# A change to a kernel

A Trainium2 kernel in raw Bass. Each change is traced through the code before it is run; then its result is given, and at the end why.

## The inputs

From the reference program:

~~~python
D_MODEL = 1024
BATCH = 1
SEQ = 1024
DEPTH = 1
HEAD_DIM = 64
RWKV_HEADS = 8
RWKV_WIDTH = RWKV_HEADS * HEAD_DIM
DECAY_LORA = 32
AAA_LORA = 32
ATTN_HEADS = 8
ATTN_WIDTH = ATTN_HEADS * HEAD_DIM
MIX_WIDTH = RWKV_WIDTH + ATTN_WIDTH
Q_RANK = 256
KV_RANK = 128
IDX_HEADS = 4
IDX_DIM = 64
TOPK_MAX = 256
Q_BLOCK = 128
NORM_EPS = 1e-6
LN_EPS = 1e-5
GN_EPS = 64e-5
SHIFT_SIZES = [RWKV_WIDTH, RWKV_WIDTH, RWKV_WIDTH, DECAY_LORA, AAA_LORA]
SHIFT_COLS = sum(SHIFT_SIZES)
IN_SIZES = [SHIFT_COLS, RWKV_WIDTH, Q_RANK, KV_RANK, IDX_DIM, IDX_HEADS, ATTN_WIDTH]
IN_COLS = sum(IN_SIZES)
SHIFT_SPLITS = np.cumsum(SHIFT_SIZES)[:-1].tolist()
IN_SPLITS = np.cumsum(IN_SIZES)[:-1].tolist()
DEPTH_2 = 2
MLA_HEADS = 4
QK_NOPE = 128
QK_ROPE = 64
V_HEAD = 128
Q_RANK_2 = 384
KV_RANK_2 = 256
ROPE_THETA = 10000.0
HG_HEADS = 4
HG_KEY = 128
HG_VAL = 128
HG_CHUNK = 64
MLA_WIDTH = MLA_HEADS * V_HEAD
HG_WIDTH = HG_HEADS * HG_VAL
HG_FDIM = HG_HEADS * HG_KEY
DENSE_FF = 2816
def setup_inputs(seed=0):
    out = dict(first_inputs(seed))
    for name, value in second_inputs(seed + 1).items():
        if name != "x":
            out[name + "_2"] = value
    return out
def setup_inputs(seed=0):
    import zlib
    import numpy as np
    out = dict(_drawn_inputs(seed))
    spreads = {}
    factors = {'k_k': 3.022,
     'kv_norm_g': 3.813,
     'kidx_g': 3.337,
     'kidx_b': 4.185,
     'q_a_norm_2': 4.445,
     'kv_a_norm_2': 3.872,
     'hg_lower_bounds_2': 6.107,
     'hg_out_norm_2': 4.143,
     'ffn_norm_2': 2.842}
    for name, (base, spread) in spreads.items():
        noise = np.random.default_rng([zlib.crc32(name.encode()), seed]).standard_normal(out[name].shape)
        drawn = base * np.exp(spread * noise) if base else spread * noise
        out[name] = __import__('jax').numpy.asarray(drawn.astype(out[name].dtype))
    for name, factor in factors.items():
        out[name] = (out[name] * factor).astype(out[name].dtype)
    return out
~~~

## The kernel

This version passes the check below. Parts that the changes do not touch are left out, as marked.

~~~python
import math
from contextlib import ExitStack
import numpy as np
import concourse.bass as bass
from concourse import mybir
F32 = mybir.dt.float32
F32R = mybir.dt.float32r
I32 = mybir.dt.int32
U32 = mybir.dt.uint32
ALU = mybir.AluOpType
ACT = mybir.ActivationFunctionType
AX = mybir.AxisListType.X
T = 1024
D = 1024
P = 128
NT = T // P
KD = D // P
HALF = 512
NEG = -1.0e30
TAKEN = -3.0e38
CH = 64
NCH = T // CH
# ... lines 23 to 25 left out
SLOTS = 256
NEXP = 8
# ... lines 28 to 30 left out
NPASS = (2 * T - NEXP) // ROOM + NEXP
# ... lines 32 to 51 left out
    def __init__(self, eng, sem, base=0):
        self.eng, self.sem, self.base, self.n = eng, sem, base, 0
# ... lines 54 to 57 left out
class Core:
# ... lines 59 to 64 left out
    def settle(self, eng):
        eng.sem_inc(self.passed, 1)
# ... lines 67 to 70 left out
        o, _ = VEC[name]
# ... lines 72 to 78 left out
    def sem(self, name):
        s = self.nc.alloc_semaphore(f"{self.name}_{name}")
        self.sems.append(s)
        return s
# ... lines 83 to 93 left out
def pairs(eng, count, body, first=0):
    lo, hi = first // 2, count // 2
    if hi - lo > 1:
        with eng.Fori(lo, hi, 1) as i:
            for u in range(2):
                body(2 * i + u, u, i)
    else:
        for i in range(lo, hi):
            for u in range(2):
                body(2 * i + u, u, i)
    if count % 2 and count > first:
        body(count - 1, 0, count // 2)
def load_constants(core):
    nc, d = core.nc, core.dram
    st = Stage(core, "const")
# ... lines 109 to 111 left out
        def _(sp):
            sp.dma_start(core.cst[:, :], d["constants"]).then_inc(loaded, 16)
            sp.dma_start(core.vec[:, :], d["vectors"]).then_inc(loaded, 16)
            sp.wait_ge(loaded, 32)
    st.end()
def norm_transpose(core, name, x, xT, gain, source, out=None, room=None, router=None, moves=()):
    nc = core.nc
    st = Stage(core, name)
# ... lines 120 to 128 left out
    gain_in, summed, mean, root, inverse = (st.sem(x) for x in ("gain_in", "summed", "mean", "root", "inverse"))
    scaled, turned, rounded, placed = (st.sem(x) for x in ("scaled", "turned", "rounded", "placed"))
# ... lines 131 to 228 left out
def gemm_t(core, name, weights, count, kb, xT, dest, first=0, func=ACT.Copy):
    nc = core.nc
    st = Stage(core, name)
# ... lines 232 to 234 left out
    with nc.Block(name) as block:
        @block.sync
        def _(sp):
            def load(n, u):
                src = weights[first + n] if isinstance(n, int) else \
                    weights[bass.ds(n + first, 1)].rearrange("a p n -> p (a n)")
                sp.dma_start(w[:, u, :], src).then_inc(loaded[u], 16)
            for n in range(min(2, count)):
                load(n, n)
            def ahead(n, u, i):
                sp.wait_ge(product, n - 1)
                load(n, u)
            pairs(sp, count, ahead, first=2)
        @block.tensor
        def _(pe):
            def one(n, u, i):
                pe.wait_ge(loaded[u], (i + 1) * 16)
                pe.wait_ge(psum_free, n + 1)
                for k in range(kb):
                    for h in range(2):
                        last = nc.tensor.matmul(core.ps[:, 2 * u + h, :], w[:, u, k * P:(k + 1) * P],
                                                xT[:, k, h * HALF:(h + 1) * HALF], start=(k == 0), stop=(k == kb - 1))
                last.then_inc(product, 1)
            pairs(pe, count, one)
        @block.scalar
        def _(act):
            act.sem_inc(psum_free, 2)
            def one(n, u, i):
                act.wait_ge(product, n + 1)
                nc.scalar.activation(dest(n), core.ps[:, 2 * u:2 * u + 2, :].rearrange("p a n -> p (a n)"),
                                     func).then_inc(psum_free, 1)
            pairs(act, count, one)
    st.end()
def projections(core, name, weights, xT, segments):
    nc = core.nc
    st = Stage(core, name)
    raw = st.sb("raw", [P, 2, KD * P])
# ... lines 272 to 291 left out
    with nc.Block(name) as block:
        @block.sync
        def _(sp):
            def load(n, u):
                src = weights[n] if isinstance(n, int) else weights[bass.ds(n, 1)].rearrange("a p n -> p (a n)")
                sp.dma_start(raw[:, u, :], src).then_inc(loaded[u], 16)
            for n in range(min(2, total)):
                load(n, n)
            def ahead(n, u, i):
                sp.wait_ge(split, n - 1)
                load(n, u)
            pairs(sp, total, ahead, first=2)
# ... lines 304 to 345 left out
        def _(dve):
            def split_block(n, u):
                dve.wait_ge(rounded, n + 1)
                nc.vector.tensor_tensor(low[:, u, :], raw[:, u, :], high[:, u, :].bitcast(F32), ALU.subtract).then_inc(split, 1)
            pairs(dve, total, lambda n, u, i: split_block(n, u))
    st.end()
def rwkv_operands(core, big, small, decay_end, bonus, rate, cum):
    nc, d = core.nc, core.dram
    st = Stage(core, "operands")
# ... lines 355 to 367 left out
     bounded, inverse, spreaded, turned, unit, products, heads, removed, decayed, grown) = (
        st.sem(x) for x in ("loaded", "zeroed", "ones", "scaled", "step", "own_scaled", "own_step", "keyed", "squared", "lowrank", "lora",
                            "gates", "scanned", "eased", "keys", "lengths", "rooted", "bounded", "inverse", "spread", "turned", "unit",
                            "products", "heads", "removed", "decayed", "grown"))
    with nc.Block("operands") as block:
        @block.sync
        def _(sp):
            sp.dma_start(up[:, 0, :], d["w_up"]).then_inc(loaded, 16)
            sp.dma_start(up[:, 1, :], d["a_up"]).then_inc(loaded, 16)
            sp.wait_ge(loaded, 32)
        @block.gpsimd
        def _(pool):
            nc.gpsimd.memset(bonus[:, :, 0:1], 0.0).then_inc(zeroed, 1)
            for j in range(4):
                pool.wait_ge(eased, j + 1)
                pool.wait_ge(unit, j + 1)
                nc.gpsimd.tensor_tensor(A[:, j, :], A[:, j, :], KK[:, j, :], ALU.mult).then_inc(removed, 1)
# ... lines 385 to 439 left out
        def _(pe):
            pe.wait_ge(loaded, 32)
            pe.wait_ge(lowr, 2)
            for j in range(4):
                if j >= 2:
                    pe.wait_ge(gates, 2 * (j - 1))
                for h in range(2):
                    for m in range(2):
                        rows = slice(32 * m, 32 * m + 32)
# ... lines 449 to 539 left out
def rwkv_chunks(core, big, decay_end, moves):
    nc = core.nc
    st = Stage(core, "chunks")
# ... lines 543 to 558 left out
    q_ready, q_copied, upd_ready, updated = ([st.sem(f"{x}{g}") for g in range(2)] for x in ("q_ready", "q_copied", "upd_ready", "updated"))
# ... lines 560 to 579 left out
    with nc.Block("chunks") as block:
        @block.sync
        def _(sp):
            for to, source in moves:
                sp.dma_start(to, source).then_inc(fetched_beside, 16)
            sp.wait_ge(fetched_beside, 16 * len(moves))
# ... lines 586 to 611 left out
        def _(pe):
# ... lines 613 to 616 left out
            def body(p, n, m, u):
# ... lines 618 to 651 left out
                def products(b):
# ... lines 653 to 841 left out
    st = Stage(core, "rwkv_out")
# ... lines 843 to 852 left out
        st.sem(x) for x in ("loaded", "sums", "centred", "squared", "counted", "meanvar", "rooted", "inverse", "spread", "turned",
                            "scaled", "added", "up", "up_done", "latent_made", "latent_done", "absorbed", "absorb_done"))
    with nc.Block("rwkv_out") as block:
        @block.sync
        def _(sp):
            sp.dma_start(down[:, :, :], d["spill_down"][:, 0:2, :]).then_inc(loaded, 16)
            for n in range(4):
                sp.dma_start(w_uq[:, n, :], d["w_uq"][n]).then_inc(loaded, 16)
            sp.dma_start(latent_T, d["spill_down"][:, 2, :]).then_inc(loaded, 16)
            sp.dma_start(w_uk[:, :, :], d["w_uk"]).then_inc(loaded, 16)
            sp.dma_start(w_uv[:, :, :], d["w_uv"]).then_inc(loaded, 16)
            sp.wait_ge(loaded, 16 * 8)
# ... lines 865 to 978 left out
    st = Stage(core, name)
# ... lines 980 to 983 left out
    mean_ready, centred_done, squared, sums, meansq, rooted, inverse, spreaded, turned, d_link = (
        st.sem(x) for x in ("mean_ready", "centred", "squared", "sums", "meansq", "rooted", "inverse", "spread", "turned", "d_link"))
# ... lines 986 to 1016 left out
        def _(act):
            for i, g in enumerate(groups):
                if g[4]:
                    act.wait_ge(centred_done, 1)
                for b in g[0]:
                    nc.scalar.activation(sq[:, b, :], x[:, b, :], ACT.Square).then_inc(squared, 1)
            for i, g in enumerate(groups):
                act.wait_ge(meansq, i + 1)
                nc.scalar.activation(stat[:, 1, i, :], stat[:, 0, i, :], ACT.Sqrt).then_inc(rooted, 1)
                act.wait_ge(inverse, i + 1)
                nc.scalar.activation(spread[i], stat[:, 2, i, :].unsqueeze(2).to_broadcast([P, NT, P]), ACT.Copy).then_inc(spreaded, 1)
# ... lines 1028 to 1061 left out
    st = Stage(core, name)
    turned, free = st.sem("turned"), st.sem("free")
# ... lines 1064 to 1066 left out
        def _(pe):
            for n, g in enumerate(groups):
                if n >= 2:
                    pe.wait_ge(free, n - 1)
                for m, (_, src) in enumerate(g):
                    last = nc.tensor.transpose(core.ps[:, n % 2, m * P:(m + 1) * P], src, core.c("eye"))
                last.then_inc(turned, 1)
        @block.scalar
        def _(act):
            for n, g in enumerate(groups):
                act.wait_ge(turned, n + 1)
                for m, (dst, _) in enumerate(g):
                    last = nc.scalar.activation(dst, core.ps[:, n % 2, m * P:m * P + dst.shape[1]], ACT.Copy)
                last.then_inc(free, 1)
# ... lines 1081 to 1085 left out
def projections_and_keys(core, name, weights, first, xT, segments, idxT, keysT, weight, masks, relu, seen, order, buf):
    nc = core.nc
    st = Stage(core, name)
    raw = st.sb("raw", [P, 2, KD * P])
# ... lines 1090 to 1118 left out
    with nc.Block(name) as block:
        @block.sync
        def _(sp):
            for n in range(N):
                if n >= 2:
                    sp.wait_ge(split, n - 1)
                sp.dma_start(raw[:, n % 2, :], weights[first + n]).then_inc(loaded[n % 2], 16)
# ... lines 1126 to 1194 left out
        def _(pool):
            for n in range(N):
                u = n % 2
                pool.wait_ge(rounded, n + 1)
                if n >= 2:
                    pool.wait_ge(product, n - 1)
                if n >= 1 and spread(n) > spread(n - 1) + 1:
                    pool.wait_ge(compared, WIDE * (spread(n - 1) + 2))
                nc.gpsimd.tensor_tensor(low[:, u, :], raw[:, u, :], high[:, u, :].bitcast(F32), ALU.subtract).then_inc(split, 1)
        @block.vector
        def _(dve):
# ... lines 1206 to 1230 left out
            value = level[:, :].bitcast(F32)
# ... lines 1232 to 1274 left out
def attention(core, name, heads, scores, values, masks, scale, outT, fill=False, moves=()):
    nc = core.nc
    st = Stage(core, name)
    masked_s = st.sb("masked", [P, 2, T])
# ... lines 1279 to 1286 left out
    with nc.Block(name) as block:
# ... lines 1288 to 1290 left out
            def _(sp):
                for to, source in moves:
                    sp.dma_start(to, source).then_inc(moved, 16)
                sp.wait_ge(moved, 16 * len(moves))
        if fill:
            blank = st.sb("blank", [P, D])
            blanked, filled = st.sem("blanked"), st.sem("filled")
            @block.gpsimd
            def _(pool):
                nc.gpsimd.memset(blank[:, :], 0.0).then_inc(blanked, 1)
            @block.sync
            def _(sp):
                sp.wait_ge(blanked, 1)
                for j in range(NPASS):
                    sp.dma_start(core.dram["y_slot"][j * ROOM:(j + 1) * ROOM, :].rearrange("(b p) n -> p b n", b=3),
                                 blank[0:ROOM // 3, :].unsqueeze(1).to_broadcast([ROOM // 3, 3, D])).then_inc(filled, 16)
                sp.wait_ge(filled, 16 * NPASS)
# ... lines 1308 to 1384 left out
def pair_products(core, name, dst, units, gate=None, scale=1.0, rows=P):
    nc = core.nc
    st = Stage(core, name)
# ... lines 1388 to 1390 left out
        def _(pe):
            for n, parts in enumerate(units):
                if n >= 4:
                    pe.wait_ge(free, n - 3)
                for h in range(2):
                    for m, (w, x) in enumerate(parts):
                        last = nc.tensor.matmul(core.ps[0:rows, 2 * (n % 4) + h, :], w, x[:, h * HALF:(h + 1) * HALF],
                                                start=(m == 0), stop=(m == len(parts) - 1))
                last.then_inc(product, 1)
# ... lines 1400 to 1403 left out
            def _(act):
                for n in range(len(units)):
                    act.wait_ge(product, n + 1)
                    nc.scalar.activation(dst(n), ps(n), ACT.Copy, scale=scale).then_inc(free, 1)
        else:
            @block.vector
            def _(dve):
                for n in range(len(units)):
                    dve.wait_ge(product, n + 1)
                    nc.vector.tensor_tensor(dst(n), ps(n), gate(n), ALU.mult).then_inc(free, 1)
# ... lines 1414 to 1416 left out
    st = Stage(core, name)
# ... lines 1418 to 1420 left out
        def _(sp):
            for dst, src in moves:
                sp.dma_start(dst, src).then_inc(loaded, 16)
            sp.wait_ge(loaded, 16 * len(moves))
    st.end()
def product_and_norm(core, name, xT, weights, source, gain_row, normed, out=None, router=False):
    nc = core.nc
    st = Stage(core, name)
# ... lines 1429 to 1431 left out
    raw = st.sb("raw", [P, 2, HALF])
# ... lines 1433 to 1439 left out
    rows = None if out is None else st.sb("rows", [P, 2, D])
# ... lines 1441 to 1444 left out
    router_in, turned, copied, scored = (st.sem(n) for n in ("router_in", "turned", "copied", "scored"))
# ... lines 1446 to 1448 left out
    (xin, gain_in, rounded, split, used, product, added, summed, eased, mean, root, inverse, scaled, written) = (
        st.sem(n) for n in ("xin", "gain_in", "rounded", "split", "used", "product", "added", "summed", "eased", "mean", "root",
                            "inverse", "scaled", "written"))
# ... lines 1452 to 1594 left out
def lift_and_norm(core, name, w_q, w_k, w_v, down, queries, keys, values, key_rope, table, oT, gain, gated, sq):
    nc = core.nc
    st = Stage(core, name)
    units = [(w_k[n], (3, 4)) for n in range(4)] + [(w_q[n], (0, 1, 2)) for n in range(8)]
    U = len(units)
    raw = st.sb("raw", [P, 2, 3 * P])
# ... lines 1601 to 1616 left out
     v_made, v_placed, squared, sums, gated_done, meansq, rooted, inverse, spreaded, turned, normed) = (
        st.sem(x) for x in ("loaded_v", "rounded", "split", "x_rounded", "x_split", "product", "freed_a", "freed_d", "key_scaled",
                            "key_made", "key_placed", "v_rounded", "v_split", "v_made", "v_placed", "squared", "sums", "gated",
                            "meansq", "rooted", "inverse", "spread", "turned", "normed"))
    with nc.Block(name) as block:
        @block.sync
        def _(sp):
            for n in range(U):
                if n >= 2:
                    sp.wait_ge(split, n - 1)
                sp.dma_start(raw[:, n % 2, 0:size(n)], units[n][0]).then_inc(loaded[n % 2], 16)
                if n == 3:
                    sp.dma_start(raw_v[:, :, :], w_v.rearrange("(k p) n -> p k n", p=P)).then_inc(loaded_v, 16)
        @block.tensor
        def _(pe):
# ... lines 1632 to 1670 left out
            for b in range(NT):
# ... lines 1672 to 1675 left out
                rows = slice(b * P, (b + 1) * P)
# ... lines 1677 to 1684 left out
        def _(act):
            copy = nc.scalar.activation
            def round_unit(n):
# ... lines 1688 to 1690 left out
                copy(high[:, n % 2, 0:size(n)], raw[:, n % 2, 0:size(n)], ACT.Copy).then_inc(rounded, 1)
# ... lines 1692 to 1725 left out
        def _(dve):
            tt = nc.vector.tensor_tensor
            def split_unit(n):
                dve.wait_ge(rounded, n + 1)
                part = (slice(None), n % 2, slice(0, size(n)))
                tt(low[part], raw[part], high[part].bitcast(F32), ALU.subtract).then_inc(split, 1)
# ... lines 1732 to 1763 left out
def projections_and_norms(core, name, weights, xT, segments, down, room, z, gains, table=None):
    nc = core.nc
    st = Stage(core, name)
    raw = room[:, 0:2, :]
# ... lines 1768 to 1779 left out
    squared, pooled, sums, meansq, rooted, inverse, spreaded, turned = (
        st.sem(x) for x in ("squared", "pooled", "sums", "meansq", "rooted", "inverse", "spread", "turned"))
# ... lines 1782 to 1792 left out
    with nc.Block(name) as block:
        @block.sync
        def _(sp):
            def load(n, u):
                src = weights[n] if isinstance(n, int) else weights[bass.ds(n, 1)].rearrange("a p n -> p (a n)")
                sp.dma_start(raw[:, u, :], src).then_inc(loaded[u], 16)
            for u in range(2):
                sp.sem_inc(loaded[u], 16)
            if table is not None:
                sp.dma_start(room[:, 2, :].bitcast(I32), core.dram["positions"].to_broadcast([P, T])).then_inc(angles, 16)
            def ahead(n, u, i):
                sp.wait_ge(split, n - 1)
                load(n, u)
            pairs(sp, total, ahead, first=2)
        @block.tensor
        def _(pe):
            def one(n, u, seg, m, i):
                pe.wait_ge(split, n + 1)
                pe.wait_ge(psum_free, n + 1)
                core.settle(pe)
# ... lines 1813 to 1819 left out
            def behind(s):
# ... lines 1821 to 1833 left out
            blocks(pe, one, behind)
        @block.scalar
        def _(act):
            act.sem_inc(psum_free, 2)
            def round_block(n_loads, u):
                act.wait_ge(loaded[u], n_loads)
                nc.scalar.activation(high[:, u, :], raw[:, u, :], ACT.Copy).then_inc(rounded, 1)
            round_block(16, 0)
            def one(n, u, seg, m, i):
                if not isinstance(n, int) or n + 1 < total:
                    if not isinstance(n, int) or n >= 1:
# ... lines 1845 to 1849 left out
            def behind(s):
# ... lines 1851 to 1867 left out
            blocks(act, one, behind)
        @block.vector
        def _(dve):
            def split_block(n, u):
                dve.wait_ge(rounded, n + 1)
                nc.vector.tensor_tensor(low[:, u, :], raw[:, u, :], high[:, u, :].bitcast(F32), ALU.subtract).then_inc(split, 1)
# ... lines 1874 to 1890 left out
            first = segments[0][0] + 2
            summed = segments[0][0] + segments[1][0] + 2
# ... lines 1893 to 1896 left out
            pairs(dve, first, lambda n, u, i: split_block(n, u), first=2)
# ... lines 1898 to 1905 left out
            pairs(dve, summed, lambda n, u, i: split_block(n, u), first=first)
# ... lines 1907 to 1910 left out
            for n in range(summed, summed + 3):
# ... lines 1912 to 1915 left out
            for n in range(summed + 3, total):
# ... lines 1917 to 1923 left out
def inputs_and_gates(core, name, l, xT, weights, inputs, qk, z, small):
    nc = core.nc
    st = Stage(core, name)
    raw = st.sb("raw", [P, 2, HALF])
# ... lines 1928 to 1934 left out
        st.sem(x) for x in ("shifted", "exps", "sigmoids", "ready", "logs", "decayed", "d_link"))
    tiny = 2.0 ** -60
    with nc.Block(name) as block:
        @block.sync
        def _(sp):
            for k in range(KD):
                if k >= 2:
                    sp.wait_ge(split, k - 1)
                sp.dma_start(raw[:, k % 2, :], weights[k * P:(k + 1) * P, :]).then_inc(loaded[k % 2], 16)
        @block.tensor
        def _(pe):
            for k in range(KD):
                pe.wait_ge(split, k + 1)
                for b in range(NT):
                    c = slice(b * P, (b + 1) * P)
# ... lines 1950 to 1958 left out
        def _(act):
            def round_step(k):
# ... lines 1961 to 1963 left out
                nc.scalar.activation(high[:, k % 2, :], raw[:, k % 2, :], ACT.Copy).then_inc(rounded, 1)
# ... lines 1965 to 1981 left out
        def _(dve):
            link = Links(dve, d_link)
            tt, ts = nc.vector.tensor_tensor, nc.vector.tensor_scalar
            def split_step(k):
                dve.wait_ge(rounded, k + 1)
                tt(rest[:, k % 2, :], raw[:, k % 2, :], high[:, k % 2, :].bitcast(F32), ALU.subtract).then_inc(split, 1)
# ... lines 1988 to 2008 left out
                last = ts(z[:, j, :], z[:, j, :], low[:, 7, j:j + 1], low[:, 6, j:j + 1], ALU.mult, ALU.add)
            link(last)
            split_step(4)
            link(ts(wide(z), wide(z), 1e-30, None, ALU.max))
            split_step(5)
            ts(wide(small), wide(z), tiny, 1 / tiny, ALU.min, ALU.mult).then_inc(ready, 1)
            dve.wait_ge(ready, 1)
            ts(wide(z), wide(z), tiny, None, ALU.max).then_inc(ready, 1)
            split_step(6)
            split_step(7)
            dve.wait_ge(logs, 2)
            tt(wide(z), wide(z), wide(small), ALU.add).then_inc(decayed, 1)
            dve.wait_ge(decayed, 1)
            for b in range(NT):
                dve.wait_ge(product, b + 1)
                nc.vector.tensor_copy(inputs[:, b, :], core.ps[:, b, :])
    st.end()
def decay_rows(core, name, z, log_decays):
    nc = core.nc
    st = Stage(core, name)
    turned = st.sem("turned")
    with nc.Block(name) as block:
        @block.tensor
        def _(pe):
            for b in range(NT):
                for j in range(4):
                    last = nc.tensor.transpose(core.ps[:, b, j * P:(j + 1) * P], z[:, j, b * P:(b + 1) * P], core.c("eye"))
                last.then_inc(turned, 1)
        @block.scalar
        def _(act):
            for b in range(0, NT, 2):
                act.wait_ge(turned, b + 1)
                nc.scalar.activation(log_decays[:, b, :], core.ps[:, b, :], ACT.Copy)
        @block.vector
        def _(dve):
            for b in range(1, NT, 2):
                dve.wait_ge(turned, b + 1)
                nc.vector.tensor_copy(log_decays[:, b, :], core.ps[:, b, :])
    st.end()
def gated_chunks(core, name, qk, log_decays, inputs, oT):
    nc = core.nc
    st = Stage(core, name)
    H = 4
    decays = st.sb("decays", [P, 2, 2 * P])
    value = st.sb("value", [P, 2, HALF])
    span = st.sb("span", [P, 2, H, 8, CH])
    qs = st.sb("qs", [P, 2, H, 8, CH])
    ks = st.sb("ks", [P, 2, H, 8, CH])
    prod = st.sb("prod", [P, 2, 7, CH])
    attn = st.sb("attn", [P, 2, CH])
    kt = st.sb("kt", [P, 2, P])
# ... lines 2060 to 2066 stand in the diff
    half = lambda h: slice(64 * (h // 2), 64 * (h // 2) + 64)
    o_psum = ps[:, 6, 256:512].rearrange("p (h n) -> p h n", h=H)
    def skewed(eng, ahead, behind):
        def step(n, u, i):
            ahead(n, u, i)
            behind(n - 1, 1 - u, i - (1 - u))
        ahead(0, 0, 0)
        step(1, 1, 0)
# ... lines 2075 to 2097 stand in the diff
                    pool.wait_ge(s["blank"], 4)
                if not isinstance(n, int) or n >= 1:
                    pool.wait_ge(s["o_ready"], n)
                if not isinstance(n, int) or n >= 2:
                    pool.wait_ge(s["state_new"], n * H)
                core.settle(pool)
                nc.gpsimd.tensor_copy(ends[:, u, :], span[:, u, :, 6, CH - 1]).then_inc(s["ends"], 1)
                if not isinstance(n, int) or n >= 2:
                    pool.wait_ge(s["products"], n - 1)
                    core.settle(pool)
                for l in range(LEVELS):
                    last = nc.gpsimd.tensor_tensor(split(ks[:, u, :, l, :], l, 0), split(span[:, u, :, l, :], l, 0),
                                                   split(qk[:, 1, :, bass.ds(n * CH, CH)], l, 0), ALU.mult)
# ... lines 2111 to 2132 stand in the diff
                for h in (0, 2, 1, 3):
                    p0 = 64 * (h // 2)
                    last = mm(ps[:, h, :], decays[p0:p0 + 64, u, (h % 2) * P:(h % 2 + 1) * P], core.c("spans", p0, p0 + 64),
                              start=True, stop=True)
                last.then_inc(s["summed"], 1)
            def behind(n, u, i, sums=True):
                pe.wait_ge(s["q_ready"], n + 1)
                pe.wait_ge(s["k_ready"], n + 1)
                pe.wait_ge(s["raw"], 2 * (n + 1))
                core.settle(pe)
                for l in range(7):
                    for h in (0, 2, 1, 3):
                        last = mm(ps[half(h), 4 + h % 2, l * CH:(l + 1) * CH], ks[:, u, h, l, :], qs[:, u, h, l if l < 6 else 7, :],
                                  start=True, stop=True)
                last.then_inc(s["products"], 1)
                pe.wait_ge(s["k_end"], n + 1)
                if not isinstance(n, int) or n >= 1:
                    pe.wait_ge(s["o_stored"], n)
                core.settle(pe)
                for h in (0, 2, 1, 3):
                    last = mm(ps[half(h), 6, (h % 2) * P:(h % 2 + 1) * P], ks[:, u, h, 7, :], core.c("eye"), start=True, stop=True)
                last.then_inc(s["turned"], 1)
# ... lines 2155 to 2161 stand in the diff
                    mm(ps[:, 7, h * P:(h + 1) * P], kt[:, h % 2, :], value[:, u, h * P:(h + 1) * P], start=True, stop=True)
                pe.wait_ge(s["attn_ready"], n + 1)
                pe.wait_ge(s["q_state"], n + 1)
                core.settle(pe)
                for h in range(H):
                    mm(o_psum[:, h, :], state[:, h, :], qs[:, u, h, 6, :], start=True, stop=False)
                    last = mm(o_psum[:, h, :], value[:, u, h * P:(h + 1) * P], attn[:, h % 2, :], start=False, stop=True)
                last.then_inc(s["o_ready"], 1)
            ahead(0, 0, 0)
            ahead(1, 1, 0)
            pairs(pe, NCH - 2, behind)
            behind(NCH - 2, 0, NCH // 2 - 1, sums=False)
            behind(NCH - 1, 1, NCH // 2 - 1, sums=False)
        @block.scalar
        def _(act):
            def ahead(n, u, i):
                cols = bass.ds(n * CH, CH)
                if not isinstance(n, int) or n >= 2:
                    act.wait_ge(s["products"], n - 1)
                nc.scalar.activation(ks[:, u, :, 6, :], qk[:, 1, :, cols], ACT.Copy).then_inc(s["raw"], 1)
                nc.scalar.activation(qs[:, u, :, 7, :], qk[:, 0, :, cols], ACT.Copy).then_inc(s["raw"], 1)
                if not isinstance(n, int) or n >= 2:
                    act.wait_ge(s["q_state"], n - 1)
                    act.wait_ge(s["k_end"], n - 1)
                    act.wait_ge(s["ends"], n - 1)
                    act.wait_ge(s["k_ready"], n - 1)
                act.wait_ge(s["summed"], n + 1)
                nc.scalar.activation(span[:, u, :, :, :].rearrange("p h l n -> p (h l n)"),
                                     ps[:, 0:4, :].rearrange("p a n -> p (a n)"), ACT.Exp).then_inc(s["span_exp"], 1)
            def behind(n, u, i, spans=True):
                act.wait_ge(s["turned"], n + 1)
                act.wait_ge(s["o_ready"], n + 1)
                nc.scalar.activation(kt[:, :, :], ps[:, 6, 0:256].rearrange("p (h n) -> p h n", h=2), ACT.Copy).then_inc(s["k_rows"], 1)
                if spans:
                    ahead(n + 2, u, i + 1)
                act.wait_ge(s["o_ready"], n + 2)
                nc.scalar.activation(oT[:, :, bass.ds(n * CH, CH)], o_psum, ACT.Copy).then_inc(s["o_stored"], 1)
            ahead(0, 0, 0)
            ahead(1, 1, 0)
            pairs(act, NCH - 2, behind)
            behind(NCH - 2, 0, NCH // 2 - 1, spans=False)
            behind(NCH - 1, 1, NCH // 2 - 1, spans=False)
        @block.vector
        def _(dve):
            def scores(n, u, i):
                dve.wait_ge(s["products"], n + 1)
                if not isinstance(n, int) or n >= 1:
                    dve.wait_ge(s["attn_ready"], n)
                nc.vector.tensor_tensor(prod[:, :, :, :], ps[:, 4:6, :].rearrange("p h (l n) -> p h l n", l=8)[:, :, 0:7],
                                        core.c("decaylevel").rearrange("p (l n) -> p l n", l=7).unsqueeze(1)
                                        .to_broadcast([P, 2, 7, CH]), ALU.mult).then_inc(s["masked"], 1)
                dve.wait_ge(s["masked"], n + 1)
                dve.wait_ge(s["o_ready"], n + 1)
                nc.vector.tensor_reduce(attn[:, :, :], prod[:, :, :, :].rearrange("p h l n -> p h n l"), AX, ALU.add)\
                    .then_inc(s["attn_ready"], 1)
            def factors(n, u, i):
                cols = bass.ds(n * CH, CH)
                dve.wait_ge(s["span_exp"], n + 1)
                if not isinstance(n, int) or n >= 2:
                    dve.wait_ge(s["o_ready"], n)
# ... lines 2222 to 2224 left out
                last.then_inc(s["q_ready"], 1)
                nc.vector.tensor_tensor(qs[:, u, :, 6, :], span[:, u, :, 6, :], qk[:, 0, :, cols], ALU.mult).then_inc(s["q_state"], 1)
            def advance(n, u, i):
                dve.wait_ge(s["o_ready"], n + 2)
                dve.wait_ge(s["ends"], n + 1)
                for h in range(H):
                    nc.vector.scalar_tensor_tensor(state[:, h, :], state[:, h, :], ends[:, u, h:h + 1],
                                                   ps[:, 7, h * P:(h + 1) * P], ALU.mult, ALU.add).then_inc(s["state_new"], 1)
# ... lines 2233 to 2236 left out
            for u in range(2):
                nc.vector.memset(qs[:, u, :, 0:6, :], 0.0).then_inc(s["blank"], 1)
                nc.vector.memset(ks[:, u, :, 0:6, :], 0.0).then_inc(s["blank"], 1)
            dve.wait_ge(s["blank"], 4)
            factors(0, 0, 0)
            step(1, 1, 0)
            pairs(dve, NCH, step, first=2)
            scores(NCH - 1, 1, NCH // 2 - 1)
            advance(NCH - 1, 1, NCH // 2 - 1)
    st.end()
def route(core, gates, slots, experts, tiles, index):
    nc, d = core.nc, core.dram
    st = Stage(core, "route")
    logits = st.sb("logits", [P, NT, NEXP])
    top = st.sb("top", [P, NT, 8])
    which = st.sb("which", [P, NT, 8], U32)
# ... lines 2253 to 2265 left out
    first = st.sb("first", [P, NPASS + 1])
    slotf = st.sb("slotf", [P, 2, NT])
    zero = st.sb("zero", [P, (NPASS + 1) * ROOM // P], U32)
    d_link, e_done, counted, cleared, listed, ranked, diffed, numbered, matched, summed, copied, spread = (
        st.sem(x) for x in ("d_link", "exp", "counted", "cleared", "listed", "ranked", "diffed", "numbered", "matched", "summed",
                            "copied", "spread"))
    pairs_of = [(k, b) for k in range(2) for b in range(NT)]
    with nc.Block("route") as block:
        @block.tensor
        def _(pe):
# ... lines 2276 to 2283 left out
            for n, (k, b) in enumerate(pairs_of):
                pe.wait_ge(matched, n + 1)
                mm(core.ps[0:1, 2, 0:ROOM], core.c("tok")[:, b:b + 1], equal[:, n % 4, :],
                   start=(n == 0), stop=(n == len(pairs_of) - 1)).then_inc(summed, 1)
# ... lines 2288 to 2293 left out
        def _(act):
            act.wait_ge(diffed, 1)
            nc.scalar.activation(g[:, 1, :], g[:, 0, :], ACT.Exp).then_inc(e_done, 1)
        @block.vector
        def _(dve):
# ... lines 2299 to 2332 left out
            for n, (k, b) in enumerate(pairs_of):
                if n >= 4:
                    dve.wait_ge(summed, n - 3)
# ... lines 2336 to 2342 left out
            link(ts(first[:, :], core.c("pass"), float(ROOM), None, ALU.mult))
            link(tt(left[:, :, :], by_expert(ex[:, 4, :]), by_pass(first[:, :]), ALU.is_le))
            link(tt(over[:, :, :], left[:, :, :], over[:, :, :], ALU.subtract))
            link(tt(ex[:, 5, :], ex[:, 4, :], ex[:, 0, :], ALU.add))
            link(tt(left[:, :, :], by_expert(ex[:, 5, :]), by_pass(first[:, :]), ALU.subtract))
            link(tt(left[:, :, :], left[:, :, :], over[:, :, :], ALU.mult))
            link(nc.vector.tensor_reduce(ef[:, :], left[:, :, :], AX, ALU.add))
            link(ts(first[:, :], ef[:, :], float(MAIN), None, ALU.is_gt))
            link(ts(ef[:, :], ef[:, :], 0.0, None, ALU.is_gt))
            link(tt(ef[:, :], ef[:, :], first[:, :], ALU.add))
            link(nc.vector.tensor_copy(tiles[:, :], ef[:, :]))
            dve.wait_ge(summed, len(pairs_of))
# ... lines 2355 to 2359 left out
        def _(pool):
            nc.gpsimd.iota(count[:, :], pattern=[[1, ROOM]], base=0, channel_multiplier=0).then_inc(numbered, 1)
            nc.gpsimd.memset(zero[:, :], 0).then_inc(cleared, 1)
            pool.wait_ge(cleared, 1)
            nc.gpsimd.dma_start(d["slot_token"].rearrange("(p n) one -> p (n one)", p=P), zero[:, :]).then_inc(listed, 16)
            pool.wait_ge(listed, 16)
    st.end()
def swiglu_passes(core, name, NC, weights, out, experts=None, tiles=None, residual=None):
    nc, d = core.nc, core.dram
    st = Stage(core, name)
    NB, AHEAD = 4, 2
# ... lines 2371 to 2373 left out
    raw = st.sb("raw", [P, NB, 3, D])
# ... lines 2375 to 2388 left out
    (summed, y_loaded, indexed, gathered, turned, x_high, x_low, rounded, split, product, silu_done, hid_made, hid_rounded, hid_split, down,
     y_copied_a, y_copied_v, written) = (
        st.sem(x) for x in ("summed", "y_loaded", "indexed", "gathered", "turned", "x_high", "x_low", "rounded", "split", "product", "silu", "hid_made",
# ... lines 2392 to 2405 left out
    def passes(eng, body, otherwise=None):
# ... lines 2407 to 2411 left out
        with eng.Fori(0, n_pass, 1) as j:
            n = eng.value_load(tiles[0:1, bass.ds(j, 1)], min_val=0, max_val=2)
# ... lines 2414 to 2420 left out
    with nc.Block(name) as block:
        @block.sync
        def _(sp):
            def fetch(e, f, v):
                row = f if e is None else e * NC + f
                src = weights[row] if isinstance(row, int) else weights[bass.ds(row, 1)].rearrange("a p n -> p (a n)")
                sp.dma_start(raw[:, v, :, :].rearrange("p a n -> p (a n)"), src).then_inc(loaded[v], 16)
# ... lines 2428 to 2441 left out
            else:
                first = sp.value_load(experts[0:1, 0:1], min_val=0, max_val=NEXP - 1)
# ... lines 2444 to 2452 left out
        def _(pool):
            def gather(j):
# ... lines 2455 to 2460 left out
                for a in range(2):
                    nc.gpsimd.indirect_dma_start(xs[:, a, :], None, d["h_rows"],
                                                 bass.IndirectOffsetOnAxis(ap=index[:, a:a + 1], axis=0)).then_inc(gathered, 16)
                pool.wait_ge(gathered, 32 * (j + 1))
            def fetch_rows(j):
                rows = slice((j % n_pass) * SLOTS, (j % n_pass + 1) * SLOTS)
                pool.dma_start(xs[:, :, :], d["h_rows"][rows, :].rearrange("(a p) n -> p a n", p=P)).then_inc(gathered, 32)
# ... lines 2468 to 2541 left out
        def _(act):
            act.sem_inc(y_copied_a, 2)
            def round_chunk(n, v, parts=(0, 1, 2)):
                if 0 in parts:
                    act.wait_ge(loaded[v], n)
                for t in parts:
                    nc.scalar.activation(high[:, v, t, :], raw[:, v, t, :], ACT.Copy).then_inc(rounded, 1)
# ... lines 2549 to 2551 left out
            def write(j):
                act.dma_start(out[bass.ds(j * SLOTS, SLOTS), :].rearrange("(a p) n -> p a n", p=P), y[:, :, :]).then_inc(written, 16)
# ... lines 2554 to 2557 left out
            def one_pass(j, width, shift):
                def one(f, u):
# ... lines 2560 to 2566 left out
                    else:
                        act.wait_ge(summed, 2 * (j * NC + f) + 1)
# ... lines 2569 to 2590 left out
        def _(dve):
# ... lines 2592 to 2603 left out
            def split_chunk(v, n, parts=(0, 1, 2)):
                for t in parts:
                    dve.wait_ge(rounded, 3 * n + t + 1)
                    nc.vector.tensor_tensor(low[:, v, t, :], raw[:, v, t, :], high[:, v, t, :].bitcast(F32), ALU.subtract).then_inc(split, 1)
# ... lines 2608 to 2611 left out
            def one_pass(j, width, shift):
                def one(f, u):
                    h = slice(0, width)
                    up = bank(u, 1, SLOTS)
                    ahead = (u + AHEAD) % NB, j * NC + f + AHEAD
# ... lines 2617 to 2654 left out
def expert_passes(core, name, NC, weights, out, experts, tiles, slots, index):
    nc, d = core.nc, core.dram
    st = Stage(core, name)
    NB, NR, AHEAD, UNITS = 4, 2, 2, 6
    KEPT = MAIN + P
    assert NC % NB == 0
    raw = st.sb("raw", [P, NR, 3, D])
# ... lines 2662 to 2676 left out
        st.sem(x) for x in ("indexed", "gathered", "turned", "x_high", "x_low", "rounded", "split", "gate", "up", "silu", "hid_made",
                            "hid_rounded", "hid_split", "down", "y_main", "y_rest", "tail_moved", "written", "padded", "tokens", "scattered"))
# ... lines 2679 to 2702 left out
    with nc.Block(name) as block:
        @block.sync
        def _(sp):
# ... lines 2706 to 2709 left out
            first = sp.value_load(experts[0:1, 0:1], min_val=0, max_val=NEXP - 1)
# ... lines 2711 to 2723 left out
        def _(pool):
# ... lines 2725 to 2730 left out
            def list_and_gather(j):
                for a in range(3):
                    first, count = tile_cols(a)
# ... lines 2734 to 2754 left out
        def _(pe):
# ... lines 2756 to 2767 left out
            def one_pass(j, width):
                pe.wait_ge(x_low, UNITS * (j + 1))
                core.settle(pe)
                def down_tile(v, a, first, last_one):
                    for h in range(2):
                        c = slice(h * HALF, (h + 1) * HALF)
                        if a < 2:
                            rows = slice(a * P, (a + 1) * P)
# ... lines 2776 to 2837 left out
        def _(act):
# ... lines 2839 to 2843 left out
            def place(a, h, n):
                first, count = tile_cols(a)
# ... lines 2846 to 2889 left out
        def _(dve):
# ... lines 2891 to 2896 left out
            def place(a, h, n):
                first, count = tile_cols(a)
# ... lines 2899 to 2942 left out
def combine_and_norm(core, x, source, gates, slots, gain_row, out):
    nc, d = core.nc, core.dram
    st = Stage(core, "combine")
    rows = st.sb("rows", [P, 2 * NT, D])
# ... lines 2947 to 2952 left out
        st.sem(n) for n in ("gain_in", "added", "squared", "mean", "root", "inverse", "normed", "written"))
    with nc.Block("combine") as block:
        @block.sync
        def _(sp):
            for b in range(NT):
                sp.dma_start(x[:, b, :], source[b * P:(b + 1) * P, :]).then_inc(loaded[b], 16)
            sp.dma_start(gain[:, :], gain_row.to_broadcast([P, D])).then_inc(gain_in, 16)
            for b in range(NT):
                sp.wait_ge(normed, b + 1)
                sp.dma_start(out[b * P:(b + 1) * P, :], x[:, b, :]).then_inc(written, 16)
            sp.wait_ge(written, 16 * NT)
        @block.gpsimd
        def _(pool):
            for n in range(2 * NT):
                b, k = divmod(n, 2)
                nc.gpsimd.indirect_dma_start(rows[:, n, :], None, d["y_slot"],
                                             bass.IndirectOffsetOnAxis(ap=slots[:, k, b:b + 1], axis=0)).then_inc(gathered[n], 16)
        @block.scalar
        def _(act):
            for b in range(NT):
                act.wait_ge(added, 2 * b + 2)
                if b >= 2:
                    act.wait_ge(squared, b - 1)
                nc.scalar.activation(junk[:, b % 2, :], x[:, b, :], ACT.Square, accum_out=stat[:, 0, b:b + 1]).then_inc(squared, 1)
                act.wait_ge(mean, b + 1)
                nc.scalar.activation(stat[:, 2, b:b + 1], stat[:, 1, b:b + 1], ACT.Sqrt).then_inc(root, 1)
# ... lines 2979 to 3010 left out
        core = Core(nc, dram, ctx)
# ... lines 3012 to 3025 left out
def expert_ffn(core, source, out):
    nc, d = core.nc, core.dram
    with nc.sbuf_tensor("gates", [P, 2, NT], F32) as gates, nc.sbuf_tensor("slots", [P, 2, NT], U32) as slots, \
            nc.sbuf_tensor("experts_of", [P, NPASS + 1], U32) as experts, nc.sbuf_tensor("tiles", [P, NPASS + 1], U32) as tiles:
# ... lines 3030 to 3036 left out
def mix_layer(core, l, table, source, out, dump):
    nc, d = core.nc, core.dram
    with ExitStack() as s1:
# ... lines 3040 to 3043 left out
        with ExitStack() as s2:
            sb2 = lambda name, shape: s2.enter_context(nc.sbuf_tensor(f"{name}{l}", shape, F32))
            qk = sb2("qk", [P, 2, 4, T])
            inputs = as_rows(mixT[:, 0:4, :])
# ... lines 3048 to 3057 left out
            log_decays = sb2("log_decays", [P, NT, HALF])
            decay_rows(core, f"decay_rows{l}", z, log_decays)
            gated_chunks(core, f"gated{l}", qk, log_decays, inputs, z)
        with ExitStack() as s2:
            sb2 = lambda name, shape: s2.enter_context(nc.sbuf_tensor(f"{name}{l}", shape, F32))
# ... lines 3063 to 3125 left out
    st = Stage(core, "index_w")
    turned = st.sem("turned")
    with nc.Block("index_w") as block:
        @block.tensor
        def _(pe):
            for b in range(NT):
                last = nc.tensor.transpose(core.ps[:, b // 4, (b % 4) * P:(b % 4 + 1) * P], small[:, b * P:(b + 1) * P], core.c("eye"))
            last.then_inc(turned, 1)
        @block.scalar
        def _(act):
            act.wait_ge(turned, 1)
            for b in range(NT):
                o = (b % 4) * P + 64
                nc.scalar.activation(weight[:, b, :], core.ps[:, b // 4, o:o + IDX_HEADS], ACT.Copy, scale=IDX_HEADS ** -0.5)
# ... lines 3140 to 3148 left out
def constants():
# ... lines 3150 to 3152 left out
    def put(name, value):
        o, w = CST[name]
        value = np.asarray(value, np.float32)
# ... lines 3156 to 3178 left out
def laid_out(a):
# ... lines 3180 to 3190 left out
    def put(name, value):
        o, wd = VEC[name]
        value = np.asarray(value).reshape(-1)
        value = np.concatenate([value, np.zeros(wd * P - value.size, value.dtype)])
# ... lines 3195 to 3260 left out
~~~

## The check

Each version is built for the chip and then run in the instruction-level simulator with its race detector on. The run must end, and the outputs must be finite and agree with the reference within bounds. A version can fail by a data race, a semaphore race, a deadlock, NaN or inf, wrong values, a read of memory that it has not written, or a refusal by the build. The simulator fills memory that was never written with NaN and refuses most reads of bytes that still belong to an earlier tile. The race detector takes semaphore waits and drains, with what follows from them, as order. Queue order serves between TensorE's matmuls and transposes, except in the row-tile case below; on another engine it does not order a compute instruction's write after an earlier compute instruction's read, whatever the distance. It also counts as data races, when nothing orders them, two engines on one PSUM bank and 32-partition quadrant, reads included; two matmuls from different row tiles of one tiling mode into one bank and quadrant; and two Pool instructions in which different Q7 cores both read or both write the same 16 partitions, the cores being counted from each operand's start partition. A wait on an engine's compute instruction covers its earlier compute instructions. Most reads of SBUF or PSUM bytes last written under another tensor's name are refused, padding included.

## Change 1, to the kernel above

~~~diff
--- before.py
+++ after.py
@@ -2060,7 +2060,7 @@
     state = st.sb("state", [P, H, P])
     ends = st.sb("ends", [P, 2, H])
     names = ("decays_in", "value_in", "state_new", "summed", "span_exp", "q_ready", "k_ready", "raw", "k_end", "products", "masked",
-             "attn_ready", "q_state", "ends", "blank", "turned", "k_rows", "o_ready", "o_stored")
+             "attn_ready", "q_state", "ends", "blank", "turned", "k_rows", "o_ready", "o_stored", "value_blank")
     s = {x: st.sem(x) for x in names}
     ps = core.ps
     split = lambda x, l, side: x.rearrange("p h (b two n) -> p h b two n", two=2, n=1 << l)[:, :, :, side]
@@ -2075,23 +2075,33 @@
         pairs(eng, NCH, step, first=2)
         behind(NCH - 1, 1, NCH // 2 - 1)
     with nc.Block(name) as block:
+        @block.sync
+        def _(sp):
+            def ahead(n, u, i):
+                if not isinstance(n, int) or n >= 2:
+                    sp.wait_ge(s["summed"], n - 1)
+                rows = slice(64 * u, 64 * u + 64)
+                for m in range(2):
+                    c = slice(256 * m, 256 * m + 256)
+                    half_rows = slice(64 * m, 64 * m + 64)
+                    sp.dma_start(decays[half_rows, u, :], log_decays[rows, bass.ds(i, 1), c].rearrange("p b n -> p (b n)"))\
+                        .then_inc(s["decays_in"], 16)
+            def behind(n, u, i):
+                if isinstance(n, int) and n == 0:
+                    sp.wait_ge(s["value_blank"], 1)
+                else:
+                    sp.wait_ge(s["o_ready"], n)
+                rows = slice(64 * u, 64 * u + 64)
+                for m in range(2):
+                    c = slice(256 * m, 256 * m + 256)
+                    sp.dma_start(value[64 * m:64 * m + 64, u, c], inputs[rows, bass.ds(i, 1), c].rearrange("p b n -> p (b n)"))\
+                        .then_inc(s["value_in"], 16)
+            skewed(sp, ahead, behind)
         @block.gpsimd
         def _(pool):
             nc.gpsimd.memset(state[:, :, :], 0.0).then_inc(s["state_new"], H)
             pool.wait_ge(s["state_new"], H)
-            nc.gpsimd.memset(value[:, :, :], 0.0).then_inc(s["value_in"], 1)
-            pool.wait_ge(s["value_in"], 1)
-            def ahead(n, u, i):
-                if not isinstance(n, int) or n >= 2:
-                    pool.wait_ge(s["summed"], n - 1)
-                    core.settle(pool)
-                rows = slice(64 * u, 64 * u + 64)
-                for m in range(2):
-                    c = slice(256 * m, 256 * m + 256)
-                    nc.gpsimd.tensor_copy(decays[64 * m:64 * m + 64, u, :], log_decays[rows, bass.ds(i, 1), c].rearrange("p b n -> p (b n)"))\
-                        .then_inc(s["decays_in"], 1)
-                    pool.wait_ge(s["decays_in"], 2 * n + m + 1)
-                    core.settle(pool)
+            nc.gpsimd.memset(value[:, :, :], 0.0).then_inc(s["value_blank"], 1)
             def behind(n, u, i):
                 pool.wait_ge(s["span_exp"], n + 1)
                 if isinstance(n, int) and n < 2:
@@ -2111,22 +2121,15 @@
                 last.then_inc(s["k_ready"], 1)
                 nc.gpsimd.tensor_tensor(ks[:, u, :, 7, :], span[:, u, :, 7, :], qk[:, 1, :, bass.ds(n * CH, CH)], ALU.mult)\
                     .then_inc(s["k_end"], 1)
-                pool.wait_ge(s["k_end"], n + 1)
-                core.settle(pool)
-                rows = slice(64 * u, 64 * u + 64)
-                for m in range(2):
-                    c = slice(256 * m, 256 * m + 256)
-                    nc.gpsimd.tensor_copy(value[64 * m:64 * m + 64, u, c], inputs[rows, bass.ds(i, 1), c].rearrange("p b n -> p (b n)"))\
-                        .then_inc(s["value_in"], 1)
-                    pool.wait_ge(s["value_in"], 2 * n + m + 2)
-                    core.settle(pool)
-            skewed(pool, ahead, behind)
+            behind(0, 0, 0)
+            behind(1, 1, 0)
+            pairs(pool, NCH, behind, first=2)
         @block.tensor
         def _(pe):
             mm = nc.tensor.matmul
             pe.sem_inc(s["o_ready"], 1)
             def ahead(n, u, i):
-                pe.wait_ge(s["decays_in"], 2 * n + 2)
+                pe.wait_ge(s["decays_in"], 32 * n + 32)
                 if not isinstance(n, int) or n >= 1:
                     pe.wait_ge(s["span_exp"], n)
                 core.settle(pe)
@@ -2155,7 +2158,7 @@
                 if sums:
                     ahead(n + 2, u, i + 1)
                 pe.wait_ge(s["k_rows"], n + 1)
-                pe.wait_ge(s["value_in"], 2 * (n + 1) + 1)
+                pe.wait_ge(s["value_in"], 32 * (n + 1))
                 pe.wait_ge(s["state_new"], (n + 1) * H)
                 core.settle(pe)
                 for h in range(H):
~~~

### Trace

1. The diff, in order.
   - Hunk 1: a new semaphore `value_blank` joins `names`.
   - Hunk 2: a new `@block.sync` queue issues two DMAs per chunk into `decays` (slot u, +16 each on `decays_in`) and two into `value` (slot u, +16 each on `value_in`), run by `skewed`. The pool's decay copies and their waits go. The pool's memset of `value` now counts on `value_blank`, and the pool no longer waits on it.
   - Hunk 3: the pool's `value` copies, its wait on `k_end` and its settles go. The pool runs `behind` alone for n = 0, 1 and then `pairs` from 2.
   - Hunk 3, tensor part: the wait on `decays_in` becomes `32 * n + 32`.
   - Hunk 4: the wait on `value_in` becomes `32 * (n + 1)`.

2. Does each DMA read the right rows? Chunk n = 2i + u reads `log_decays[rows, bass.ds(i, 1), c]` with rows 64u..64u+63 and 256 columns. It writes `decays[half_rows, u, :]`, 64 partitions by 256 floats. For n = 5, i = 2 and u = 1: rows 64-127 of tile 2, as in the removed copy. Both sides step partitions in dim 0 only, both are float32, and both lie in SBUF, so SP may issue them. The bytes match those of the removed `tensor_copy`.

3. Is the zero fill still ahead of the `value` writes? SP runs `ahead(0)`, `ahead(1)`, `behind(0)`. The last waits on `value_blank` >= 1 before its DMA, and later DMAs on that queue are issued after that wait. The DMA cannot meet the memset. The half never copied keeps its zeros under the name `value`.

4. Are the slots free when rewritten? `ahead(2)` waits for `summed` >= 1, so the span matmuls of chunk 0 have read `decays` slot 0. A middle trip, `ahead(9)`, waits for 8, covering chunk 7 in slot 1. For `value`, `pe.sem_inc(s["o_ready"], 1)` makes the count one high: `behind(2)` waits for 2, which is chunk 0 finished; `behind(15)` waits for 15, chunk 13 finished. The matmuls into bank 7 that also read `value` come before the counted matmul of the same chunk on TensorE. Both slot reuses are ordered.

5. Can the queues block each other? SP order is a0, a1, b0, a2, b1, a3, b2. TensorE does ahead 0, ahead 1, then in `behind(0)` asks for `ahead(2)` before `value_in`. SP's a2 needs `summed` 1, which ahead 0 gives; b1 needs `o_ready` 1, given at the start; a3 needs `summed` 2; b2 needs `o_ready` 2, from `behind(0)`. The last, b15, needs 15, which TensorE reaches after `behind(13)`. No cycle appears.

6. Do the removed pool waits uncover anything? The wait on `k_end` preceded the `value` copies. Writing `ks` slot u again at n + 2 is preceded by `o_ready` >= n + 2, which means chunk n is finished, and TensorE itself had waited for `k_end` >= n + 1 there. ScalarE's rewrite of `span` waits on `k_end`, `ends` and `k_ready`. The remaining pool accesses keep their own waits.

7. Does `decays_in` >= 32 prove that chunk 0 has landed? The increments are 16 from each of four DMAs: chunk 0 with m = 0 and 1, chunk 1 with m = 0 and 1. In the new queue
   `if not isinstance(n, int) or n >= 2: sp.wait_ge(s["summed"], n - 1)`
   puts no wait before n = 0 or n = 1. `skewed` calls `ahead(0, 0, 0)`, then `step(1, 1, 0)` calls `ahead(1, 1, 0)` first. So all four are issued one after another, and the semaphore's total to come is 64.

8. TensorE waits `pe.wait_ge(s["decays_in"], 32 * n + 32)`, which is 32 at n = 0. The Trainium skill on DMA says that a DMA's increment is up to sixteen separate +1 writes from engines that finish independently, that DMAs from one queue do not complete in issue order, and that two in flight on one semaphore can satisfy a wait meant for the first; it asks for one semaphore per in-flight slot. Here, +1 writes from chunk 0's and chunk 1's DMAs can together make 32 while part of slot 0 is unwritten. Different increments can meet this wait.

9. Does anything else order them? Another route from these DMAs to TensorE would be a wait by another engine, such as SP, on `decays_in`, and there is none in the block. `core.settle(pe)` comes after the wait and adds to another semaphore. The old pool code waited on each copy (`2 * n + m + 1`) before issuing the next, and that serialisation is gone. In the steady state too, `ahead(n)` is issued once `summed` reaches n - 1, while chunk n - 1's DMAs may still be in flight, so the wait at 32n stays ambiguous.

10. `value_in` likewise. `behind(1)` waits for `o_ready` >= 1, met by the initial increment, and `ahead(2)` waits only for `summed` >= 1. Neither needs the DMAs of `behind(0)` to have landed, so chunks 0 and 1 can overlap on `value_in`, and TensorE's wait for 32 can be met by a mixture.

11. Weighing: addresses, slot reuse, zero fill and progress all close. The shared DMA semaphores do not. The four unguarded DMAs at the start are issued on every schedule, and the first wait, 32 on `decays_in`, is reached before any product. The consequences, an unordered read of `decays` (a data race) or stale or NaN values, follow from that wait. The forecast is a semaphore race on `decays_in`, with `value_in` behind it.

Verdict before the run: it fails with a semaphore race (chance of passing: 5 in 100).

### Result

The version failed with a semaphore race.

~~~text
SemaphoreRace: PE (I-10114) waits for semaphore $101 gated0_decays_in >= 32, which can be met by SP (I-9942) (incremented it to 16), SP (I-9943) (incremented it to 32) and also by SP (I-9944) (incremented it to 48), SP (I-9945) (incremented it to 64): on hardware the wait may pass after either.
~~~

## Trying a fix

Steps 7 and 8 found this: I-9942 and I-9943 are chunk 0's DMAs, I-9944 and I-9945 chunk 1's, all on `decays_in`. Step 10 gives the same slip on `value_in`. Each buffer slot needs its own semaphore, waited for at 32 per use.

~~~diff
--- before.py
+++ after.py
@@ -2060,5 +2060,6 @@
     state = st.sb("state", [P, H, P])
     ends = st.sb("ends", [P, 2, H])
-    names = ("decays_in", "value_in", "state_new", "summed", "span_exp", "q_ready", "k_ready", "raw", "k_end", "products", "masked",
+    names = ("decays_in0", "decays_in1", "value_in0", "value_in1",
+             "state_new", "summed", "span_exp", "q_ready", "k_ready", "raw", "k_end", "products", "masked",
              "attn_ready", "q_state", "ends", "blank", "turned", "k_rows", "o_ready", "o_stored", "value_blank")
     s = {x: st.sem(x) for x in names}
@@ -2086,5 +2087,5 @@
                     half_rows = slice(64 * m, 64 * m + 64)
                     sp.dma_start(decays[half_rows, u, :], log_decays[rows, bass.ds(i, 1), c].rearrange("p b n -> p (b n)"))\
-                        .then_inc(s["decays_in"], 16)
+                        .then_inc(s[f"decays_in{u}"], 16)
             def behind(n, u, i):
                 if isinstance(n, int) and n == 0:
@@ -2096,5 +2097,5 @@
                     c = slice(256 * m, 256 * m + 256)
                     sp.dma_start(value[64 * m:64 * m + 64, u, c], inputs[rows, bass.ds(i, 1), c].rearrange("p b n -> p (b n)"))\
-                        .then_inc(s["value_in"], 16)
+                        .then_inc(s[f"value_in{u}"], 16)
             skewed(sp, ahead, behind)
         @block.gpsimd
@@ -2130,5 +2131,5 @@
             pe.sem_inc(s["o_ready"], 1)
             def ahead(n, u, i):
-                pe.wait_ge(s["decays_in"], 32 * n + 32)
+                pe.wait_ge(s[f"decays_in{u}"], 32 * i + 32)
                 if not isinstance(n, int) or n >= 1:
                     pe.wait_ge(s["span_exp"], n)
@@ -2159,5 +2160,5 @@
                     ahead(n + 2, u, i + 1)
                 pe.wait_ge(s["k_rows"], n + 1)
-                pe.wait_ge(s["value_in"], 32 * (n + 1))
+                pe.wait_ge(s[f"value_in{u}"], 32 * i + 32)
                 pe.wait_ge(s["state_new"], (n + 1) * H)
                 core.settle(pe)
~~~

Slot u gets two DMAs per i, so 32 * i + 32 needs both halves of every chunk so far. The next pair on `decays_in` waits for `summed` of chunk n - 2, and on `value_in` for its `o_ready`; TensorE raises both after the earlier wait, so no later increment competes. The risks are two more semaphores, a wrong i in `skewed`, and a fault the first message hid, such as an order the removed pool waits supplied. These look small. Chance of passing: 86 in 100.

The patched version passed the check.

The run confirms the patched version under the simulator and its race detector; it was not run on a chip. The patch cures the fault: each wait counts one slot's DMAs, and the DMAs of neighbouring chunks may still overlap. It gives up no part of the change and costs two more semaphores. The split of `decays_in` was not run alone, so the need for the split of `value_in` rests on step 10's argument.

## Why change 1 failed

The rule that decides the case stands in the Trainium skill's DMA page: each DMA's increment is several +1 writes from engines that finish independently, so DMAs in flight on one semaphore can fill each other's count. Before the change the pool waited for each copy before it issued the next.

A chip would be exposed too: the page reports stale reads measured on trn2 from this pattern.

The trace in hindsight. The forecast was right. Steps 7 and 8 decided it, and step 9 rightly excludes another order through SP.

Step 10 names a second fault, on `value_in`. The message does not report it, but the same rule applies; the patched version splits that semaphore as well, so it does not have it.

To carry over. When a wait counts only some of a semaphore's increments, as here once copies that were awaited one by one became DMAs, check that every increment it does not count is ordered after the wait or after the increments that it counts. If one is ordered after neither and can stand in for one that it counts, the wait is ambiguous.
